# A change to a kernel

A Trainium2 kernel in raw Bass. Each change is traced through the code before it is run; then its result is given, and at the end why.

## The inputs

From the reference program:

~~~python
D_MODEL = 2048
BATCH = 1
SEQ = 128
DEPTH = 1
DEC_BATCH = 1
DEC_SEQ = 256
PAST_LEN = 128
GRID_W = 64
HEAD_DIM = 128
D_MIX = D_MODEL
D_ATTN = D_MIX // 2
D_CONV = D_MIX - D_ATTN
N_HEADS = D_ATTN // HEAD_DIM
N_KV_HEADS = 2
GQA_GROUP = N_HEADS // N_KV_HEADS
D_KV = N_KV_HEADS * HEAD_DIM
CONV_WIDTH = 3
N_EXPERTS = 16
EC_CAPACITY_FACTOR = 2
D_FF_EXPERT = D_MODEL // 2
Q_BLOCK = 128
ROPE_THETA = 10000.0
RMS_EPS = 1e-6
D_IN_PROJ = D_ATTN + 2 * D_KV + 3 * D_CONV
N_MOD = 6
kernel_name = "hybrid_attn_shortconv_ec_moe_dit_step"
_drawn_inputs = setup_inputs
def setup_inputs(seed: int = 0) -> dict:
    key = jax.random.key(seed)
    ks = jax.random.split(key, 24)
    f32 = jnp.float32
    nrm = lambda k, shape, s: jax.random.normal(k, shape, f32) * s
    d_in_s = D_MODEL ** -0.5
    return {
        "x_prompt": nrm(ks[0], (BATCH, SEQ, D_MODEL), 1.0),
        "x_sample": nrm(ks[1], (DEC_BATCH, DEC_SEQ, D_MODEL), 1.0),
        "cache_k": nrm(ks[2], (DEC_BATCH, DEPTH, PAST_LEN, N_KV_HEADS, HEAD_DIM), 1.0),
        "cache_v": nrm(ks[3], (DEC_BATCH, DEPTH, PAST_LEN, N_KV_HEADS, HEAD_DIM), 1.0),
        "c": nrm(ks[4], (DEC_BATCH, D_MODEL), 1.0),
        "c_ctx": nrm(ks[5], (D_MODEL,), 1.0),
        "w_ada": nrm(ks[6], (DEPTH, D_MODEL, N_MOD * D_MODEL), 0.5 * d_in_s),
        "b_ada": nrm(ks[7], (DEPTH, N_MOD * D_MODEL), 0.02),
        "g_norm1": 1.0 + nrm(ks[8], (DEPTH, D_MODEL), 0.02),
        "w_in": nrm(ks[9], (DEPTH, D_MODEL, D_IN_PROJ), d_in_s),
        "g_q": 1.0 + nrm(ks[10], (DEPTH, HEAD_DIM), 0.02),
        "g_k": 1.0 + nrm(ks[11], (DEPTH, HEAD_DIM), 0.02),
        "conv_w": nrm(ks[12], (DEPTH, CONV_WIDTH, D_CONV), CONV_WIDTH ** -0.5),
        "g_attn_out": 1.0 + nrm(ks[13], (DEPTH, D_ATTN), 0.02),
        "g_conv_out": 1.0 + nrm(ks[14], (DEPTH, D_CONV), 0.02),
        "w_out": nrm(ks[15], (DEPTH, D_MIX, D_MODEL), D_MIX ** -0.5),
        "g_norm2": 1.0 + nrm(ks[16], (DEPTH, D_MODEL), 0.02),
        "w_router": nrm(ks[17], (DEPTH, D_MODEL, N_EXPERTS), d_in_s),
        "w_gate": nrm(ks[18], (DEPTH, N_EXPERTS, D_MODEL, D_FF_EXPERT), d_in_s),
        "w_up": nrm(ks[19], (DEPTH, N_EXPERTS, D_MODEL, D_FF_EXPERT), d_in_s),
        "w_down": nrm(ks[20], (DEPTH, N_EXPERTS, D_FF_EXPERT, D_MODEL), D_FF_EXPERT ** -0.5),
    }
def setup_inputs(seed=0):
    import zlib
    import numpy as np
    out = dict(_drawn_inputs(seed))
    spreads = {}
    factors = {'g_norm1': 2.997, 'g_q': 8.0, 'g_attn_out': 8.0, 'g_conv_out': 8.0, 'g_norm2': 8.0}
    for name, (base, spread) in spreads.items():
        noise = np.random.default_rng([zlib.crc32(name.encode()), seed]).standard_normal(out[name].shape)
        drawn = base * np.exp(spread * noise) if base else spread * noise
        out[name] = __import__('jax').numpy.asarray(drawn.astype(out[name].dtype))
    for name, factor in factors.items():
        out[name] = (out[name] * factor).astype(out[name].dtype)
    return out
~~~

## The kernel

This version passes the check below. Parts that the changes do not touch are left out, as marked.

~~~python
from contextlib import ExitStack
import numpy as np
import concourse.bass as bass
from concourse import mybir
F32 = mybir.dt.float32
F32R = mybir.dt.float32r
ALU = mybir.AluOpType
ACT = mybir.ActivationFunctionType
AX_X = mybir.AxisListType.X
P = 128
D = 2048
KC = D // P
T_CTX, T_LAT = 128, 256
T = T_CTX + T_LAT
NT = T // P
HD = 128
NH, NKV = 8, 2
GROUP = NH // NKV
D_ATTN = NH * HD
D_CONV = D - D_ATTN
AC = D_ATTN // P
CCH = D_CONV // P
D_KV = NKV * HD
N_MOD = 6
NE = 16
FF = D // 2
FC = FF // P
# ... lines 28 to 30 left out
ES = 64
# ... lines 32 to 36 left out
SLOT = 4096
BLK = 512
UC = 256
# ... lines 40 to 43 left out
COLS = [(0, T_CTX), (T_CTX, T)]
STREAM = [2, 4, 5]
HERE = 4
# ... lines 47 to 53 stand in the diff
ADDED = range(HERE, KC)
ADDS_AT = {s: 2 for s in (3, 4, 5, 7, 8, 9, 10, 11, 12, 13, 14)} | {s: 1 for s in (2, 15)}
USES_3 = 2 * KC + HERE + 1
ADA_USES = USES_3 + 1
BLOCKS = [(0, 768), (768, 768), (1536, 512)]
A_BUFS, B_BUFS = 8, 9
PIECES = [(0, (k,)) for k in range(KC)] + [(1, (k,)) for k in range(KC)] + [(2, (2 * n, 2 * n + 1)) for n in range(KC // 2)]
PIECE_ENDS = [KC, 2 * KC, 2 * KC + KC // 2]
PIECE_SEM = [k % A_BUFS for k in range(KC)] + [k % B_BUFS for k in range(KC)] + 2 * [7, 8, 0, 1]
PIECE_FREE = [max(k - A_BUFS + 1, 0) for k in range(KC)] + [9, 10, 11, 12, 13, 14, 15, 16, 16] + [KC + k - B_BUFS + 1 for k in range(B_BUFS, KC)] + \
# ... lines 64 to 68 left out
U_Q = 8
ATT = 2
CTX_UNITS = NH // 2
# ... lines 72 to 78 left out
MATS = [("g", 0), ("u", 0), ("g", 1), ("d", 0), ("u", 1), ("d", 1)]
PER_PAIR = 2 * len(MATS)
RING = 8
WIDE = RING // 2
LAST = PER_PAIR * (PAIRS - 1)
FIRST_BANKS = [1, 2, 5, 6]
LAST_MATS = [("g", 0), ("u", 0), ("g", 1), ("u", 1)]
TAIL = [(0, 512), (512, 512), (1024, 512), (1536, 256), (1792, 256)]
TAIL_BANKS = [2, 3]
SEND_BANKS = [[4, 5, 6], [7, 0, 1]]
RES_BANKS = [1, 5, 6, 7]
ROW_SENDS = [(c, t) for c in (0, 2, 1, 3) for t in range(NT)]
ROW_BANKS = [4, 5, 6, 7, 4, 5, 6, 7, 4, 5, 7, 0]
# ... lines 92 to 98 stand in the diff
          g_attn_out, g_conv_out, w_out, g_norm2, w_router, w_gate, w_up, w_down, consts,
          y_prompt, y_sample, state_k, state_v):
    with ExitStack() as ctx:
        def sb(name, shape):
            return ctx.enter_context(nc.sbuf_tensor(name, shape, F32))
        def sem(name):
            return ctx.enter_context(nc.semaphore(name))
# ... lines 106 to 108 left out
        ring = sb("ring", [P, RING, SLOT])
# ... lines 110 to 114 left out
        def parts_at(name, n, at):
            return nc.alloc_sbuf_tensor_at(name, [P, n], F32R, offset=at)
# ... lines 117 to 124 left out
        def w_part(u, part):
            o = (u % PARTS * 2 + part) * UNIT
# ... lines 127 to 136 left out
        q_rows = mix[:, AC * T:AC * T + NT * D_ATTN].rearrange("p (n d) -> p n d", n=NT)
        qT = mixT[:, 0:AC, :]
        at = [0]
        def piece(n):
            at[0] += n
            assert at[0] <= KC * T
            return hid[:, at[0] - n:at[0]]
        kv_flat = piece(NT * 2 * D_KV)
        kv_rows = kv_flat.rearrange("p (n d) -> p n d", n=NT)
        kT = piece(NKV * 512).rearrange("p (h t) -> p h t", h=NKV)
        kc = piece(D_KV)
        vc = piece(D_KV)
        assert at[0] == AC * T
# ... lines 150 to 154 left out
        tmp = hid[:, at[0] - 2 * T - 3 * T_LAT:at[0]]
        gqk = piece(2 * HD)
        at[0] = cu_at = KC * T - 3 * T
# ... lines 158 to 170 left out
        in_parts = [ring[:, 4 + at // SLOT:7, :].rearrange("p s n -> p (s n)")[:, at % SLOT:at % SLOT + b_width]
                    for at in (own, own + b_width, KC * T + own, KC * T + own + b_width)]
# ... lines 173 to 181 left out
        added_up = [ring[:, 6, 0:D], ring[:, 6, D:2 * D]]
        added_up_3 = [res[:, 0:D], res[:, D:2 * D]]
# ... lines 184 to 243 left out
        bank = [psum[:, i, :] for i in range(8)]
# ... lines 245 to 250 left out
        hi_ready, lo_ready, unit_used = sem("hi_ready"), sem("lo_ready"), sem("unit_used")
        h_hi, h_parts_ready = sem("h_hi"), sem("h_parts_ready")
        normed, mix_hi = sem("normed"), sem("mix_hi")
        ada_landed = [sem("ada_landed0"), sem("ada_landed1")]
        ada_free = sem("ada_free")
        ones_set, add_done = sem("ones_set"), sem("add_done")
        x_saved, x_back, chunk_in, add_done_3 = sem("x_saved"), sem("x_back"), sem("chunk_in"), sem("add_done_3")
        moe_landed = [sem(f"moe_landed{n}") for n in range(WIDE)]
        tail_landed = [[sem(f"tail_landed{n}_{half}") for half in range(2)] for n in range(len(TAIL))]
        moe_used, half_used = sem("moe_used"), sem("half_used")
        vec_turned, vec_ready, cond_ready = sem("vec_turned"), sem("vec_ready"), sem("cond_ready")
        x_turned, x_out_dve, x_out_act = sem("x_turned"), sem("x_out_dve"), sem("x_out_act")
        sq_ready, sq_added, sums_done = sem("sq_ready"), sem("sq_added"), sem("sums_done")
# ... lines 264 to 276 left out
        vecs_in, perm_moved, perm_ready, padded = sem("vecs_in"), sem("perm_moved"), sem("perm_ready"), sem("padded")
        router_ready = sem("router_ready")
        logits_done, logits_out, logits_turned, shifted, exp2_done, aff_ready = sem("logits_done"), sem("logits_out"), sem("logits_turned"), sem("shifted"), sem("exp2_done"), sem("aff_ready")
# ... lines 280 to 285 stand in the diff
        y_out, y_last, sent, added = sem("y_out"), sem("y_last"), sem("sent"), sem("added")
        last_out = sem("last_out")
        res_turned, res_out, g2_set, g2_turned, g2_out = sem("res_turned"), sem("res_out"), sem("g2_set"), sem("g2_turned"), sem("g2_out")
# ... lines 289 to 299 left out
        o_b = D_ATTN + 2 * D_KV
        o_c, o_u = o_b + D_CONV, o_b + 2 * D_CONV
        U_QKV = 2 * o_b // UC
        U_CONV = 2 * 3 * D_CONV // UC
        U_OUT = 2 * D // UC
        U_ALL = U_QKV + U_CONV + U_OUT
        OUT_UNITS = [(0, 0), (1, 0), (0, 1), (1, 1)] + [(b, half) for b in range(2, U_OUT // 2) for half in range(2)]
        DRAINED = [[], [], [0], [1, 2], [3]] + [[s - 1] for s in range(5, U_OUT + 1)]
        def tail_slot(b, e):
            width = TAIL[b][1]
            flat = ring[:, WIDE_AT[min(b, WIDE - 1)]:WIDE_AT[min(b, WIDE - 1)] + 2, :].rearrange("p s n -> p (s n)")
            at = e * FC * width + (SLOT if b == WIDE else 0)
            return flat[:, at:at + FC * width].rearrange("p (f n) -> p f n", f=FC)
# ... lines 313 to 321 left out
        def _(sp):
            for n in range(NT):
                src = x_prompt[0] if n == 0 else x_sample[0, (n - 1) * P:n * P, :]
                sp.dma_start(x_rows[:, n, :], src).then_inc(x_in[n], 16)
            def piece_load(n):
                b, ks = PIECES[n]
                col, width = BLOCKS[b]
                if PIECE_FREE[n]:
                    sp.wait_ge(w_used, PIECE_FREE[n])
                if b < 2:
                    src = ada_rows[ks[0] * P:(ks[0] + 1) * P, 0:2 * D].rearrange("p (m n) -> p m n", m=2)[:, :, col:col + width]
                    sp.dma_start(piece_buf(n).rearrange("p (m n) -> p m n", m=2), src).then_inc(piece_in[PIECE_SEM[n]], 16)
                else:
                    for m in range(2):
                        src = ada_rows[ks[0] * P:(ks[-1] + 1) * P, m * D + col:m * D + col + width].rearrange("(k p) n -> p k n", p=P)
                        dst = piece_buf(n)[:, m * len(ks) * width:(m + 1) * len(ks) * width]
                        sp.dma_start(dst.rearrange("p (k n) -> p k n", n=width), src).then_inc(piece_in[PIECE_SEM[n]], 16)
            def unit_start(u, more=0):
                if u >= RAW:
                    sp.wait_ge(lo_ready, more + (u - RAW + 1))
            def unit_load(u, src, half, col, more=0):
                unit_start(u, more)
                sp.dma_start(raw_unit(u).rearrange("p (k n) -> p k n", n=UC), src[:, 8 * half:8 * half + 8, bass.ds(col, UC)])\
                    .then_inc(raw_landed[u % RAW], 16)
            def wide_load(u, k, n, col, width):
                unit_start(u)
                sp.dma_start(raw_unit(u).rearrange("p (k n) -> p k n", k=n), in_rows[:, k:k + n, col:col + width])\
                    .then_inc(raw_landed[u % RAW], 16)
            for what in START_LOADS:
                if what in range(len(PIECES)):
                    piece_load(what)
# ... lines 353 to 363 stand in the diff
                    for n in range(2):
                        sp.dma_start(perm_raw[64 * (j % 2):64 * (j % 2) + 64, m - 3, n, 8 * (j // 2):8 * (j // 2) + 8],
                                     mod_rows[0][32 * j + n:32 * j + n + 1, :]).then_inc(perm_moved, 16)
            def chunk_load(k):
                if k:
                    sp.wait_ge(add_done_3, 2 * k)
                else:
                    sp.wait_ge(x_saved, 16)
                sp.dma_start(chunk_3, ada_rows[k * P:(k + 1) * P, 3 * D:4 * D]).then_inc(chunk_in, 16)
            for s in range(U_CONV + U_OUT):
                if s < U_CONV:
                    unit_load(U_QKV + s, in_rows, s % 2, s // 6 * UC + (o_u, o_c, o_b)[s % 6 // 2])
                else:
                    b, half = OUT_UNITS[s - U_CONV]
                    unit_load(U_QKV + s, out_rows, half, b * UC)
                if s == CONV_ADDS[0]:
# ... lines 380 to 392 stand in the diff
                    src = down_rows[bass.ds(pair * 2 * FF + e * FF + part * BLK, BLK), :].rearrange("(p j) n -> p j n", j=4)
                else:
                    src = (gate_rows if what == "g" else up_rows)[bass.ds(pair * 2 * D + e * D + part * 1024, 1024), :]\
                        .rearrange("(p k) n -> p k n", k=8)
# ... lines 397 to 403 stand in the diff
                src = down_rows[first:first + BLK, col:col + width].rearrange("(p j) n -> p j n", j=4)
                sp.dma_start(tail_slot(b, e)[:, 4 * half:4 * half + 4, :], src).then_inc(tail_landed[b][half], 16)
            sp.wait_ge(unit_used, U_QKV + U_CONV)
            def first_load(slot):
                q = WIDE_AT.index(slot // 2 * 2)
                src = (up_rows if slot % 2 else gate_rows)[q // 2 * 1024:(q // 2 + 1) * 1024, :].rearrange("(p k) n -> p k n", k=8)
                dst = ring[:, slot, :].rearrange("p (k n) -> p k n", k=4)
                sp.dma_start(dst, src[:, q % 2 * 4:q % 2 * 4 + 4, :]).then_inc(moe_landed[q], 16)
            for slot in FIRST_LOADS:
                if slot == 7:
                    sp.wait_ge(add_done, 2 * len(ADDED))
                if slot == 6:
                    sp.wait_ge(ada_free, 2 + ADA_USES)
                if slot == 0:
                    sp.wait_ge(lo_ready, U_ALL)
                if slot == 1:
                    sp.wait_ge(unit_used, U_ALL - 1)
                if slot == 2:
                    sp.wait_ge(unit_used, U_ALL)
# ... lines 423 to 431 stand in the diff
                sp.wait_ge(moe_used, j + 1)
                expert_load((j + WIDE) // PER_PAIR, (j + WIDE) % PER_PAIR)
            with sp.Fori(1, PAIRS - 1) as i:
                for j in range(PER_PAIR):
                    sp.wait_ge(moe_used, PER_PAIR * i + (j + 1))
                    expert_load(i + (j + WIDE) // PER_PAIR, (j + WIDE) % PER_PAIR)
            for j in range(WIDE):
                sp.wait_ge(moe_used, LAST + j + 1)
                expert_load(PAIRS - 1, j + WIDE, mats=LAST_MATS)
            for b in range(len(TAIL)):
                sp.wait_ge(moe_used, LAST + min(WIDE + b + 1, 2 * WIDE))
# ... lines 443 to 445 left out
            for b, (col, width) in enumerate(TAIL):
                cols = slice(col, col + width)
                sp.wait_ge(last_out, NT * (b + 1))
                sp.dma_start(y_prompt[0, :, cols], y_rows[:, 0, cols]).then_inc(y_stored, 16)
                sp.dma_start(y_sample[0, :, cols].rearrange("(n p) d -> p n d", p=P), y_rows[:, 1:NT, cols]).then_inc(y_stored, 16)
            sp.wait_ge(y_stored, 16 * 2 * len(TAIL))
        @block.gpsimd
        def _(pool):
            nc.gpsimd.memset(ones, 1.0).then_inc(ada_free, 1)
            nc.gpsimd.memset(cond, 0.0).then_inc(ada_free, 1)
# ... lines 456 to 459 left out
            def ada_load(m, k, j, added=False):
                if added:
                    pool.wait_ge(add_done, 2 * (k - 2 - ADDED[0]) + 2)
                else:
                    pool.wait_ge(ada_free, k + (KC * STREAM.index(m) + 1))
# ... lines 465 to 474 left out
        def _(pe):
# ... lines 476 to 478 left out
            def turn_groups(groups, src, banks, done, free):
                for g in groups:
                    free(g)
                    for j in range(4):
                        last = nc.tensor.transpose(banks[g % len(banks)][:, j * P:(j + 1) * P], src(g, j), ident[:, :])
                    last.then_inc(done, 1)
# ... lines 485 to 489 left out
            turn_groups(range(12), lambda g, j: x_rows[:, g // 4, (g % 4 * 4 + j) * P:(g % 4 * 4 + j + 1) * P],
# ... lines 491 to 494 left out
            def ada(out, k, weights, first):
                for j in range(4):
                    last = mm(out[32 * j:32 * j + 32, :], cond[:, k, :], weights[:, j * BLK:(j + 1) * BLK], first, k == KC - 1)
                return last
            def turn_mod(out, rows):
                for j in range(4):
                    last = nc.tensor.transpose(out[:, j * P:(j + 1) * P], rows[:, j * P:(j + 1) * P], ident[:, :])
                last.then_inc(mod_turned, 1)
            pe.wait_ge(cond_ready, 1)
            def piece(n):
# ... lines 505 to 507 left out
                for kk, k in enumerate(ks):
                    for j in range(4):
                        at = (j // 2 * len(ks) + kk) * width + j % 2 * width // 2
                        last = mm(bank[0][32 * j:32 * j + 32, 0:width // 2], cond[:, k, :], piece_buf(n)[:, at:at + width // 2], k == 0, k == KC - 1)
# ... lines 512 to 517 left out
            for n in range(PIECE_ENDS[0]):
                piece(n)
                if n == KC // 2 - 1:
                    pe.wait_ge(ada_free, 2)
# ... lines 522 to 524 left out
            def event(m, k):
                i = STREAM.index(m)
                if k < KC:
                    t = KC * i + k
                    if k == 0 and i:
                        pe.wait_ge(mod_read, i)
                    pe.wait_ge(ada_landed[t % 2], 16 * (t // 2 + 1))
                    ada(bank[0], k, ada_buf[t % 2], k == 0).then_inc(ada_free, 1)
                else:
                    pe.wait_ge(mod_rows_out, i + 1)
                    turn_mod(bank[0], mod_rows[0])
            def partition_sums(out, sums, first):
                for n in range(2):
                    for j in range(4):
                        last = mm(out[32 * j:32 * j + 32, :], add_rows_of[:, 1 - n:33 - n], sums[n][:, j * BLK:(j + 1) * BLK], first and n == 0, n == 1)
                last.then_inc(ada_free, 1)
            THREE = ((0, 0), (0, 1), (1, 0))
            def weights_tile(u, kk, j, part):
                return w_part(u, part)[:, kk * UC + j * P:kk * UC + (j + 1) * P]
            def events(place):
                for m, k in EVENT_SETS[place]:
                    event(m, k)
            for k in range(KC):
# ... lines 548 to 551 left out
                for t in range(NT):
                    for half in range(2):
                        for wp, hh in THREE:
                            o = k % 2 * D_ATTN + half * BLK
# ... lines 556 to 567 left out
            for u in range(U_Q, U_QKV):
                pe.wait_ge(lo_ready, u + 1)
                for kk in range(4):
                    k = 4 * (u - U_Q) + kk
                    for t in range(NT):
                        if k == 0:
                            pe.wait_ge(qkv_out, 4 + t)
                        for wp, hh in THREE:
                            last = mm(bank[4 + t][:, :], hp[:, hh, k, t * P:(t + 1) * P], w_part(u, wp)[:, kk * BLK:(kk + 1) * BLK],
# ... lines 577 to 579 left out
                    if kk == 3:
                        last.then_inc(unit_used, 1)
                    if (u - U_Q, kk) in SETS_KV:
                        events(len(SETS_Q) + SETS_KV.index((u - U_Q, kk)))
# ... lines 584 to 599 left out
            def unit(n):
# ... lines 601 to 603 left out
                v = [kv_rows[:, t, D_KV + kv * HD:D_KV + (kv + 1) * HD] for t in range(NT)]
# ... lines 605 to 634 left out
            def half_chunk(u, j, half, values, ready=None, out=None):
                out = out or 1 + j
                for kk in range(8):
                    k = 8 * half + kk
                    if ready:
                        ready(k)
                    for wp, hh in THREE:
                        last = mm(bank[out][:, 0:T], weights_tile(u, kk, j, wp), values(hh, k),
                                  k == 0 and wp + hh == 0, k == KC - 1 and wp == 1)
                return last
            for s in range(U_CONV):
                u, g = U_QKV + s, s // 2 * 2
# ... lines 647 to 655 left out
                if s in SETS_CONV:
                    events(SETS_CONV[s])
                if s == CONV_SUMS:
                    pe.wait_ge(ones_set, 3)
                    pe.wait_ge(add_done_3, 2 * KC)
                    pe.wait_ge(o_out, ATT_UNITS)
                    partition_sums(bank[7], added_up_3, True)
                if s == CONV_SUMS + 1:
                    pe.wait_ge(mod_rows_out, ORDER.index(3) + 1)
                    turn_mod(bank[7], mod_rows[0])
                if 0 <= s - ATT < NT:
                    turn_qk(s - ATT)
                if 0 <= s - ATT - 3 < ATT_UNITS:
# ... lines 669 to 680 left out
            for n in range(4):
                b, half = OUT_UNITS[n]
                u = U_QKV + U_CONV + n
# ... lines 684 to 695 left out
            def out_half(b, half):
                u = U_QKV + U_CONV + 2 * b + half
# ... lines 698 to 706 left out
            def router(chunks):
                for k in chunks:
                    j = 32 * (k % 4)
                    pe.wait_ge(x1_ready, k + 1)
                    for n, (lo, hi) in enumerate(COLS):
                        last = mm(bank[5 + n][j:j + NE, lo:hi], wr_gain3[n][:, k, :], xT[:, k, lo:hi], k < 4, k >= KC - 4)
# ... lines 713 to 722 left out
            def sums(squares, n):
# ... lines 724 to 728 left out
            sums(ssum2, 0)
            router(range(KC - 1, KC)).then_inc(logits_done, 1)
            pe.wait_ge(sq2_ready, KC)
            sums(sq2[1], 1).then_inc(sums_done, 1)
# ... lines 733 to 736 left out
            rows_banks = [bank[n] for n in ROWS_BANKS]
            def rows_free(g):
                if g >= len(rows_banks):
# ... lines 740 to 751 stand in the diff
            pe.wait_ge(rank_ready, 1)
            for h in range(2):
                last = nc.tensor.transpose(bank[2][:, h * RT:(h + 1) * RT], rank[:, h * P:(h + 1) * P], ident[0:RT, 0:RT])
            last.then_inc(rank_turned, 1)
            def gather_rows(out, q, kks):
                for kk in kks:
                    k = 4 * q + kk
                    for t in range(NT):
                        last = mm(out[:, kk * PW:(kk + 1) * PW], h2_rows[:, t, k * P:(k + 1) * P],
# ... lines 761 to 765 left out
                pe.wait_ge(pick_ready, i + 1)
                for q in range(4):
                    gather_quarter(q)
# ... lines 769 to 779 stand in the diff
                                  xs[:, k, e * ES:(e + 1) * ES], ring[:, slot + at, off:off + BLK], k == 0, k == KC - 1)
                return last
            def down(slot, e, part):
                for j in range(4):
                    rows = actT[:, j * P + part * ES:j * P + (part + 1) * ES]
                    for c in range(4):
                        row = ES * (c % 2 ^ e)
                        off = j % 2 * D + c * BLK
                        last = mm(bank[2 + c // 2][row:row + ES, :], rows, ring[:, slot + j // 2, off:off + BLK],
                                  part == 0 and j == 0, part == 1 and j == 3)
                return last
            def down_tail(b, out):
                width = TAIL[b][1]
                for f in range(FC):
                    if f % 4 == 0:
                        pe.wait_ge(tail_landed[b][f // 4], 32)
                    for e, rows in enumerate((actT, actT1)):
                        o = (f % 4) * P + (f // 4) * ES
                        last = mm(out[ES * e:ES * e + ES, 0:width], rows[:, o:o + ES], tail_slot(b, e)[:, f, :], f == 0, f == FC - 1)
# ... lines 799 to 810 left out
            def turn_res(groups):
                turn_groups(groups, rows_src, [bank[n] for n in RES_BANKS], res_turned, res_free)
            def send_rows(sends):
                for n in sends:
# ... lines 815 to 818 left out
                    rows = pickT[c % 2][:, t * P:(t + 1) * P]
                    mm(bank[ROW_BANKS[n]][:, :], rows, row_block(y_hi, c), True, False)
                    mm(bank[ROW_BANKS[n]][:, :], rows, row_block(y_lo, c), False, True).then_inc(row_sent, 1)
            def landed(i, q):
                pe.wait_ge(moe_landed[q % WIDE], 48 * i + 16 * (q // WIDE + 3))
# ... lines 824 to 826 left out
                    for t in range(NT):
                        last = nc.tensor.transpose(bank[2 + n][:, t * P:(t + 1) * P], give[:, t, n * ES:n * ES + P], ident[:, :])
                    last.then_inc(give_turned, 1)
# ... lines 830 to 845 stand in the diff
                        pe.wait_ge(mod_rows_out, N_MOD - 2)
                        turn_mod(bank[2], act)
                    up_or_gate(WIDE_AT[q], "u", 0, q // 2, q % 2, 3, 1).then_inc(moe_used, 1)
            def round_of(i, first=False, last_pair=False, turns_res=False):
                mats = LAST_MATS if last_pair else MATS
                if first:
# ... lines 852 to 855 left out
                for q in range(WIDE if first else 0, 2 * len(mats)):
                    what, e = mats[q // 2]
                    part, slot = q % 2, WIDE_AT[q % WIDE]
                    if part == 0 and what == "g":
# ... lines 860 to 862 left out
                    if part == 0 and what == "u":
                        pe.wait_ge(act_ready, 2 * i + e)
                    if part == 0 and what == "d":
# ... lines 866 to 868 left out
                        if not first:
                            pe.wait_ge(added, 16 * i)
                        if e or not first:
# ... lines 872 to 877 stand in the diff
                        for sub in range(2):
                            last = up_or_gate(slot, what, e, part, sub, 0, sub)
# ... lines 880 to 894 left out
                    if last_pair and q == 1:
                        pe.wait_ge(g2_set, 1)
                        pe.wait_ge(res_out, 12)
                        turn_groups(range(4), lambda g, j: g2_cols[:, 4 * g + j, :], bank[4:8], g2_turned, lambda g: None)
# ... lines 899 to 914 left out
            def send_last(b):
                first, width = TAIL[b]
# ... lines 917 to 921 left out
                for t in range(NT):
                    out, rows = bank[SEND_BANKS[b % 2][t]][:, 0:width], pickT[0][:, t * P:(t + 1) * P]
                    mm(out, rows, y_hi[:, first:first + width], True, False)
                    mm(out, rows, y_lo[:, first:first + width], False, True).then_inc(sent, 1)
            pe.wait_ge(rows_out, 12)
            pe.wait_ge(pick_ready, 1)
            round_of(0, first=True)
# ... lines 929 to 932 left out
            for what, b in TAIL_ORDER:
                if what == "s":
# ... lines 935 to 938 left out
        def _(act_e):
# ... lines 940 to 943 left out
            for src, row, n in ((c, V_C, 16), (c_ctx.rearrange("(a d) -> a d", a=1), V_CTX, 16), (g_norm1, V_G1, 16),
                                (g_norm2, V_G2, 16), (g_attn_out, V_GA, AC), (g_conv_out, V_GC, CCH)):
                a.dma_start(vec_rows[row:row + n, :], src[0].rearrange("(k p) -> k p", p=P)).then_inc(small_in, 16)
# ... lines 947 to 950 left out
            for g in range(1, 12, 2):
                a.wait_ge(x_turned, g + 1)
                t, kk = g // 4, g % 4 * 4
                copy(xT[:, kk:kk + 4, t * P:(t + 1) * P], bank[4 + g % 4][:, :].rearrange("p (j t) -> p j t", j=4))\
                    .then_inc(x_out_act, 1)
            a.wait_ge(vec_ready, 1)
            a.wait_ge(ada_free, 2)
# ... lines 958 to 976 left out
            def h_block(b, first, more):
                first_k, end_k = BLOCKS[b][0] // P, sum(BLOCKS[b]) // P
                a.wait_ge(gains_ready, b + 1)
                for k in range(first_k + 1, end_k, 2):
                    for n, (lo, hi) in enumerate(COLS):
                        last = nc.scalar.activation(xhatT[:, k, lo:hi], xhatT[:, k, lo:hi], ACT.Identity,
# ... lines 983 to 988 left out
                    if k == first:
# ... lines 990 to 1009 left out
            for n in range(2 * NT):
                if n < 2 * NT - 1:
                    a.wait_ge(qkv_acc, n + 1)
                else:
                    a.wait_ge(unit_used, U_Q)
                copy(q_rows[:, n // 2, n % 2 * BLK:(n % 2 + 1) * BLK], bank[1 + n][:, :]).then_inc(qkv_out, 1)
            for u in range(U_Q, U_QKV):
                hi_part(u + 1)
                root(stat[:, 0:2 * NT])
            for t in range(NT):
                if t < NT - 1:
                    a.wait_ge(qkv_acc, 2 * NT + t)
                else:
                    a.wait_ge(unit_used, U_QKV)
# ... lines 1024 to 1029 left out
            for s in range(U_CONV + 1):
                hi_part(U_QKV + s + 1)
                if s == 0:
                    root(stat[:, 0:2 * NT])
                if s == 1:
                    a.wait_ge(qk_ready, 5)
                    a.wait_ge(qkv_out, 3 * NT)
                    a.dma_start(state_k[0, 0].rearrange("s h d -> s (h d)"), kv_rows[:, 0, 0:D_KV]).then_inc(state_out, 16)
                    a.dma_start(state_v[0, 0].rearrange("s h d -> s (h d)"), kv_rows[:, 0, D_KV:2 * D_KV]).then_inc(state_out, 16)
# ... lines 1039 to 1049 left out
                if 0 <= n < ATT_UNITS:
# ... lines 1051 to 1053 left out
                    for i in range(2):
                        src = bank[3][:, i * P:(i + 1) * P] if n < CTX_UNITS else bank[3 + i][:, 0:3 * P]
# ... lines 1056 to 1110 left out
            def rows_copy_out(groups):
                for g in groups:
                    a.wait_ge(rows_turned, g + 1)
                    part, half = g // NT // 2, g // NT % 2
# ... lines 1115 to 1121 left out
            def silu(i, e, first):
                if first and e == 0:
                    a.wait_ge(half_used, WIDE)
# ... lines 1125 to 1164 left out
            for b, (first, width) in enumerate(TAIL):
                a.wait_ge(tail_y, b + 1)
                copy(y_hi[:, first:first + width], y_all[:, first:first + width]).then_inc(tail_hi, 1)
        @block.vector
        def _(v):
# ... lines 1170 to 1172 left out
            for g in range(0, 12, 2):
                v.wait_ge(x_turned, g + 1)
                t, kk = g // 4, g % 4 * 4
# ... lines 1176 to 1188 left out
            def invert_root(out, sums, n, done=None):
                roots[0] += 1
                ts(out, sums, 1.0 / n, EPS, ALU.mult, ALU.add).then_inc(var_ready, 1)
# ... lines 1192 to 1194 left out
                else:
                    nc.vector.reciprocal(out, out).then_inc(done, 1)
                    v.wait_ge(done, 1)
# ... lines 1198 to 1206 left out
            def mod_out(m):
                done = ORDER.index(m) + 1
                v.wait_ge(mod_turned, done)
                src = bank[{3: 7, 5: 2}.get(m, 0)][:, :].rearrange("p (c j n) -> p j c n", c=4, j=4)
# ... lines 1211 to 1214 left out
                v.wait_ge(mod_read, done)
            def gains(which, scale_m, row, chunks, done):
                lo, hi = chunks
                stt(gain[:, which, lo:hi, :], mod3[:, scale_m * KC + lo:scale_m * KC + hi, :], 1.0,
                    vecT[:, row + lo:row + hi].unsqueeze(2).to_broadcast([P, hi - lo, 2]), ALU.add, ALU.mult).then_inc(gains_ready, 1)
                v.wait_ge(gains_ready, done)
            def h_even(k):
                for n, (lo, hi) in enumerate(COLS):
                    last = ts(xhatT[:, k, lo:hi], xhatT[:, k, lo:hi], gain[:, 0, k, n:n + 1], mod3[:, k, n:n + 1], ALU.mult, ALU.add)
                last.then_inc(h_dve, 1)
            def h_block(b, first, more):
# ... lines 1226 to 1231 left out
                src = bank[7][:, 0:width // 2].rearrange("p (i j c) -> p j i c", i=half, j=4)
                for m in range(2):
                    at = m * KC + first_k
                    last = tt(mod3[:, at:at + 2 * half, :].rearrange("p (h i) n -> p h i n", h=2), src[:, 2 * m:2 * m + 2, :, 0:2],
                              biasT[:, at:at + 2 * half].rearrange("p (h i) -> p h i", h=2).unsqueeze(3).to_broadcast([P, 2, half, 2]), ALU.add)
# ... lines 1237 to 1239 left out
                for k in range(first_k, end_k, 2):
                    if k + 2 < end_k:
                        h_even(k + 2)
                    for kk in (k, k + 1):
                        v.wait_ge(h_hi, kk + 1)
                        tt(hp[:, 1, kk, :], xhatT[:, kk, :], hp[:, 0, kk, :].bitcast(F32), ALU.subtract).then_inc(h_parts_ready, 1)
                    if k == first:
# ... lines 1247 to 1257 left out
            def prep(b):
                src, g0 = (q_rows[:, :, b * UC:(b + 1) * UC], 0) if b < 4 else (kv_rows[:, :, 0:D_KV], HD)
                rows = src.rearrange("p t (h d) -> p t h d", d=HD)
# ... lines 1261 to 1265 left out
                sums = stat[:, 0:2 * NT]
                ch.link(tt(squares, rows, rows, ALU.mult))
                ch.link(nc.vector.tensor_reduce(sums.rearrange("p (t h) -> p t h", t=NT), squares, AX_X, ALU.add))
                invert_root(sums, sums, HD)
                ch.link(tt(rows, rows, sums.rearrange("p (t h) -> p t h", t=NT).unsqueeze(3).to_broadcast(shape), ALU.mult))
                ch.link(tt(rows, rows, gqk[:, g0:g0 + HD].unsqueeze(1).unsqueeze(1).to_broadcast(shape), ALU.mult))
                table = rope.rearrange("p (t x) -> p t x", t=NT - 1)
                four = [P, NT - 1, 2, 32]
                for axis in range(2):
                    x1, x2 = (rows[:, 1:NT, :, 64 * axis + 32 * n:64 * axis + 32 * n + 32] for n in range(2))
# ... lines 1276 to 1287 left out
            def after_events(place):
                for m, k in EVENT_SETS[place]:
                    if k == KC - 1:
                        v.wait_ge(ada_free, 2 + KC * (STREAM.index(m) + 1))
# ... lines 1292 to 1294 left out
            def chunk_add(k):
                v.wait_ge(chunk_in, 16 * (k + 1))
                if k == 0:
                    v.wait_ge(x_saved, 16)
                for n in range(2):
                    if k == 0:
                        ts(added_up_3[n], chunk_3, cond[:, k, n:n + 1], None, ALU.mult).then_inc(add_done_3, 1)
                    else:
                        v.wait_ge(add_done_3, 2 * k + n - 1)
                        stt(added_up_3[n], chunk_3, cond[:, k, n:n + 1], added_up_3[n], ALU.mult, ALU.add).then_inc(add_done_3, 1)
            for n in range(U_QKV - U_Q):
                lo_part(U_Q + n + 1)
                prep(n)
            def taps(m):
# ... lines 1309 to 1312 left out
                for lo, hi in COLS:
                    last = stt(cv[:, lo + 1:hi], cu[:, j, lo:hi - 1], tap[0], cv[:, lo + 1:hi], ALU.mult, ALU.add)
                ch.link(last)
                for lo, hi in COLS:
                    last = stt(cv[:, lo:hi - 1], cu[:, j, lo + 1:hi], tap[2], cv[:, lo:hi - 1], ALU.mult, ALU.add)
                ch.link(last)
            def conv_chunk(b, j):
                src = bank[1 + j][:, 0:T]
                if j == 0:
                    v.wait_ge(conv_acc, b + 1)
                else:
                    v.wait_ge(unit_used, U_QKV + 2 * b + 2)
                if b % 3 == 0:
                    copy(cu[:, j, :], src).then_inc(conv_out, 1)
                elif b % 3 == 1:
                    v.wait_ge(conv_out, 2 * b + j - 1)
                    tt(cu[:, j, :], src, cu[:, j, :], ALU.mult).then_inc(conv_out, 1)
                else:
                    m = b // 3 * 2 + j
                    tt(mixT[:, AC + m, :], src, cv, ALU.mult).then_inc(conv_out, 1)
# ... lines 1333 to 1349 left out
            for s in range(U_CONV + 1):
# ... lines 1351 to 1365 left out
                    ts(stat[:, 12:14], stat[:, 10:12], -SCALE, None, ALU.mult).then_inc(max_ready, 1)
                if s < U_CONV:
                    lo_part(U_QKV + s + 1)
                    if s - 1 in SETS_CONV:
                        after_events(SETS_CONV[s - 1])
                    if s == CONV_SUMS + 1:
                        v.wait_ge(ada_free, 2 + USES_3)
                        v.wait_ge(perm_moved, 16 * 8)
                        copy(mod_rows[0], bank[7][:, :]).then_inc(mod_rows_out, 1)
                    if s == CONV_SUMS + 2:
                        mod_out(3)
                if s == 0:
                    prep(4)
# ... lines 1379 to 1407 left out
                if s == ATT_END + 1:
                    v.wait_ge(sums_done, 2)
                    invert_root(ssum[0], bank[3][:, 0:T], D_ATTN)
# ... lines 1411 to 1422 left out
            lo_part(U_QKV + U_CONV + 1)
            v.wait_ge(sums_done, 3)
            invert_root(ssum[1], bank[4][:, 0:T], D_CONV)
            for k in range(CCH):
# ... lines 1427 to 1430 left out
                if k == 2:
                    lo_part(U_QKV + U_CONV + 2)
            mix_lo(KC - 1)
            ch.link(nc.vector.memset(ssum2, 0.0))
            v.wait_ge(x_back, 16)
            def x1_chunk(c):
                if c % 2 == 0:
                    v.wait_ge(out_acc, c // 2 + 1)
                else:
                    v.wait_ge(unit_used, U_QKV + U_CONV + (3 + c // 2 if c < 4 else c + 1))
                src = bank[FIRST_BANKS[c] if c < 4 else 1 + c % 2]
                for n, (lo, hi) in enumerate(COLS):
                    last = stt(xT[:, c, lo:hi], src[:, lo:hi], mod3[:, 2 * KC + c, n:n + 1], xT[:, c, lo:hi],
# ... lines 1444 to 1468 left out
            def ada_add(count):
                for i in range(adds[0], adds[0] + count):
# ... lines 1471 to 1473 left out
                    if i < 2:
                        v.wait_ge(unit_used, U_QKV + U_CONV)
                        ts(added_up[n], ada_buf[t % 2], cond[:, k, n:n + 1], None, ALU.mult).then_inc(add_done, 1)
                    else:
                        v.wait_ge(add_done, i - 1)
                        stt(added_up[n], ada_buf[t % 2], cond[:, k, n:n + 1], added_up[n], ALU.mult, ALU.add).then_inc(add_done, 1)
                adds[0] += count
            for s in range(1, U_OUT + 1):
# ... lines 1482 to 1486 left out
                if 1 < s < U_OUT - 1:
                    lo_part(U_QKV + U_CONV + s + 1)
# ... lines 1489 to 1528 left out
            for cap, rows in ((CAP_CTX, RT), (CAP_LAT - CAP_CTX, NE)):
# ... lines 1530 to 1558 left out
            def xs_out(i, quarters):
                v.wait_ge(perm_ready, 1)
                for q in quarters:
                    v.wait_ge(gathered, 4 * i + (q + 1))
                    src = bank[4 + q][:, :].rearrange("p (k e s) -> p k e s", k=4, e=2)
                    dst = xs[:, 4 * q:4 * q + 4, :].rearrange("p k (e s) -> p k e s", e=2)
                    for n, (lo, hi) in enumerate(((0, CAP_CTX), (CAP_CTX, ES))):
                        scale = perm_raw[:, 1, n, 4 * q:4 * q + 4].unsqueeze(2).unsqueeze(3).to_broadcast([P, 4, 2, hi - lo])
                        tt(dst[:, :, :, lo:hi], src[:, :, :, lo:hi], scale, ALU.mult).then_inc(xs_scaled, 1)
# ... lines 1568 to 1572 left out
            def first_rows(gathered_in, kks, done):
                lo_k, hi_k = kks[0], kks[-1] + 1
                v.wait_ge(perm_ready, 1)
                v.wait_ge(done, 1)
                src = gathered_in[:, :].rearrange("p (k e s) -> p k e s", k=4, e=2)
                dst = xs[:, 0:4, :].rearrange("p k (e s) -> p k e s", e=2)
# ... lines 1579 to 1590 left out
            def product(i, e, done):
                v.wait_ge(sil_ready, 2 * i + (e + 1))
                v.wait_ge(moe_used, PER_PAIR * i + done)
# ... lines 1594 to 1623 left out
            v.wait_ge(ada_free, 2 + ADA_USES)
# ... lines 1625 to 1637 left out
            for c in range(4):
                v.wait_ge(g2_out, c + 1)
                rows = row_block(y_all, c)
                tt(rows, rows, g2_slots[:, c * BLK:(c + 1) * BLK], ALU.mult).then_inc(y_scaled, 1)
# ... lines 1642 to 1644 left out
            def add_rows(sends):
                for n in sends:
                    c, t = ROW_SENDS[n]
                    v.wait_ge(row_sent, n + 1)
                    rows = y_rows[:, t, c * BLK:(c + 1) * BLK]
                    tt(rows, bank[ROW_BANKS[n]][:, :], rows, ALU.add).then_inc(row_added, 1)
# ... lines 1651 to 1660 left out
            def y_tail(b):
                first, width = TAIL[b]
# ... lines 1663 to 1667 left out
            def result(b):
                first, width = TAIL[b]
                for t in range(NT):
                    v.wait_ge(sent, 16 * (PAIRS - 2) + NT * b + t + 1)
                    rows = y_rows[:, t, first:first + width]
                    tt(rows, bank[SEND_BANKS[b % 2][t]][:, 0:width], rows, ALU.add).then_inc(last_out, 1)
# ... lines 1674 to 1678 left out
def constants():
# ... lines 1680 to 1686 left out
    for n in range(T_LAT // P):
        rows = ang[n * P:(n + 1) * P]
# ... lines 1689 to 1711 left out
~~~

## The check

Each version is built for the chip and then run in the instruction-level simulator with its race detector on. The run must end, and the outputs must be finite and agree with the reference within bounds. A version can fail by a data race, a semaphore race, a deadlock, NaN or inf, wrong values, a read of memory that it has not written, or a refusal by the build. The simulator fills memory that was never written with NaN and refuses most reads of bytes that still belong to an earlier tile.

## Change 1, to the kernel above

~~~diff
--- before.py
+++ after.py
@@ -47,7 +47,7 @@
 EVENT_SETS = [[(m, k) for k in range(first, min(first + 2, KC + 1))] for m in STREAM for first in range(0, KC + 1 if m < N_MOD - 1 else HERE, 2)]
 SETS_Q = [(12, 2), (14, 2)]
 SETS_KV = [(0, 1), (1, 3), (3, 1)]
-SETS_CONV = {s: 5 + s for s in range(13)} | {14: 18, 16: 19}
+SETS_CONV = {0: 5, 1: 6, 2: 7, 3: 8} | {4 + 2 * n: 9 + n for n in range(8)} | {19: 17, 21: 18, 23: 19}
 ORDER = [2, 4, 3, 5]
 CONV_ADDS = [1, 2, 3, 4, 5, 7, 8, 9, 10, 11, 13, 14, 15, 16, 17, 19]
 CONV_SUMS = 21
@@ -92,7 +92,7 @@
 ROWS_LATE = 9
 TAIL_ORDER = [("d", 0), ("d", 1), ("s", 0), ("d", 2), ("s", 1), ("d", 3), ("s", 2), ("s", 3), ("d", 4), ("s", 4)]
 WIDE_AT = [4, 0, 2, 6]
-FIRST_LOADS = [4, 5, 7, 0, 1, 2, 3, 6]
+FIRST_LOADS = [4, 5, 0, 1, 7, 2, 3, 6]
 HALF_FIRST = WIDE
 ROWS_BANKS = [7, 1, 2, 5, 6]
 def build(nc, x_prompt, x_sample, cache_k, cache_v, c, c_ctx, w_ada, b_ada, g_norm1, w_in, g_q, g_k, conv_w,
@@ -280,6 +280,7 @@
         aff_turned, rank_ready, rank_turned = sem("aff_turned"), sem("rank_ready"), sem("rank_turned")
         rows_turned, rows_out = sem("rows_turned"), sem("rows_out")
         first_gathered, first_xs = sem("first_gathered"), sem("first_xs")
+        first_used, first_landed = sem("first_used"), sem("first_landed")
         pick_ready, gathered, xs_ready, xs_scaled = sem("pick_ready"), sem("gathered"), sem("xs_ready"), sem("xs_scaled")
         give_ready, give_turned, giveT_ready = sem("give_ready"), sem("give_turned"), sem("giveT_ready")
         sil_ready, act_ready, act_turned, actT_ready = sem("sil_ready"), sem("act_ready"), sem("act_turned"), sem("actT_ready")
@@ -353,11 +354,11 @@
                 else:
                     u = int(what[1:])
                     wide_load(u, 2 * u, 2, 0, D_ATTN)
+            for u in range(U_Q, U_QKV):
+                wide_load(u, 4 * (u - U_Q), 4, D_ATTN, 2 * D_KV)
             sp.wait_ge(x_out_dve, 6)
             sp.wait_ge(x_out_act, 6)
             sp.dma_start(x_copy, res[:, :]).then_inc(x_saved, 16)
-            for u in range(U_Q, U_QKV):
-                wide_load(u, 4 * (u - U_Q), 4, D_ATTN, 2 * D_KV)
             def perm_move(m):
                 sp.wait_ge(mod_rows_out, ORDER.index(m) + 1)
                 for j in range(4):
@@ -380,13 +381,13 @@
                     chunk_load(0)
                 if s - 4 in CONV_ADDS[:-1]:
                     chunk_load(CONV_ADDS.index(s - 4) + 1)
-                if s - 4 == 12:
+                if s - 4 == 19:
                     perm_move(4)
                 if s - 4 == CONV_SUMS + 1:
                     sp.wait_ge(ada_free, 2 + USES_3)
                     sp.dma_start(res[:, :], x_copy).then_inc(x_back, 16)
                     perm_move(3)
-            def expert_load(pair, q, sub=None, mats=MATS):
+            def expert_load(pair, q, sub=None, mats=MATS, quarter=None):
                 what, e = mats[q // 2]
                 part, slot = q % 2, WIDE_AT[q % WIDE]
                 if what == "d":
@@ -397,7 +398,9 @@
                 rows = src.shape[1]
                 dst = ring[:, slot:slot + 2, :].rearrange("p s n -> p (s n)").rearrange("p (k n) -> p k n", k=rows)
                 lo, hi = (0, rows) if sub is None else (sub * rows // 2, (sub + 1) * rows // 2)
-                sp.dma_start(dst[:, lo:hi, :], src[:, lo:hi, :]).then_inc(moe_landed[q % WIDE], 16)
+                if quarter is not None:
+                    lo, hi = quarter * rows // 4, (quarter + 1) * rows // 4
+                sp.dma_start(dst[:, lo:hi, :], src[:, lo:hi, :]).then_inc(first_landed if quarter == 0 else moe_landed[q % WIDE], 16)
             def tail_load(b, half, e):
                 col, width = TAIL[b]
                 first = (PAIRS - 1) * 2 * FF + e * FF + half * BLK
@@ -423,9 +426,14 @@
                 if slot == 3:
                     sp.wait_ge(sums_done, 4)
                 first_load(slot)
+            sp.wait_ge(first_used, 1)
+            expert_load(0, WIDE, quarter=0)
             for j in range(HALF_FIRST):
                 sp.wait_ge(half_used, j + 1)
-                expert_load(0, j + WIDE, 0)
+                if j == 0:
+                    expert_load(0, WIDE, quarter=1)
+                else:
+                    expert_load(0, j + WIDE, 0)
                 sp.wait_ge(moe_used, j + 1)
                 expert_load(0, j + WIDE, 1)
             for j in range(HALF_FIRST, PER_PAIR):
@@ -740,12 +748,12 @@
                     pe.wait_ge(rows_out, g - len(rows_banks) + 1)
             def rows_src(g, j):
                 return xT[:, g // NT * 4 + j, g % NT * P:(g % NT + 1) * P]
-            turn_groups(range(3), rows_src, rows_banks, rows_turned, rows_free)
+            turn_groups(range(5), rows_src, rows_banks, rows_turned, rows_free)
             pe.wait_ge(aff_ready, 1)
             for h in range(2):
                 last = nc.tensor.transpose(bank[3][0:RT, h * P:(h + 1) * P], aff2[:, h, :], ident[:, :])
             last.then_inc(aff_turned, 1)
-            turn_groups(range(3, 12), rows_src, rows_banks, rows_turned, rows_free)
+            turn_groups(range(5, 12), rows_src, rows_banks, rows_turned, rows_free)
             pe.wait_ge(add_done, 2 * len(ADDED))
             partition_sums(bank[0], added_up, False)
             pe.wait_ge(rows_out, 8)
@@ -769,11 +777,9 @@
             def send_chunk(k, b):
                 n, o = k // 4 % 2, k // 8 * BLK + k % 4 * P
                 mm(bank[b][:, 0:T], y_sb[n][:, o:o + P], giveT[n], True, True).then_inc(sent, 1)
-            def up_or_gate(slot, what, e, part, sub, gate_bank, at, rows_ready=None):
-                for kk in range(4 * sub, 4 * sub + 4):
+            def up_or_gate(slot, what, e, part, sub, gate_bank, at, kks=range(4)):
+                for kk in (4 * sub + n for n in kks):
                     k = 8 * part + kk
-                    if rows_ready:
-                        rows_ready(kk)
                     for half in range(2):
                         off = kk % 4 * FF + half * BLK
                         last = mm(bank[gate_bank if what == "g" else 1][ES * half:ES * half + ES, :],
@@ -830,16 +836,16 @@
             def first_quarters():
                 gather_rows(bank[4], 0, range(2)).then_inc(first_gathered, 1)
                 gather_rows(bank[1], 0, range(2, 4)).then_inc(gathered, 1)
-                def first_ready(kk):
-                    if kk == 0:
+                for q in range(WIDE):
+                    pe.wait_ge(moe_landed[q], 32)
+                    if q == 0:
                         pe.wait_ge(first_xs, 1)
-                    if kk == 2:
+                        up_or_gate(WIDE_AT[q], "g", 0, 0, 0, 3, 0, range(2)).then_inc(first_used, 1)
                         pe.wait_ge(xs_ready, 1)
-                for q in range(WIDE):
-                    if q:
+                        up_or_gate(WIDE_AT[q], "g", 0, 0, 0, 3, 0, range(2, 4)).then_inc(half_used, 1)
+                    else:
                         pe.wait_ge(xs_ready, q + 1)
-                    pe.wait_ge(moe_landed[q], 32)
-                    up_or_gate(WIDE_AT[q], "g", 0, q // 2, q % 2, 3, 0, first_ready if q == 0 else None).then_inc(half_used, 1)
+                        up_or_gate(WIDE_AT[q], "g", 0, q // 2, q % 2, 3, 0).then_inc(half_used, 1)
                     if q + 1 < WIDE:
                         gather_quarter(q + 1)
                     if q == 0:
@@ -872,6 +878,8 @@
                             pe.wait_ge(y_out, 2 * i + e)
                         turn_act(i, e)
                     landed(i, q)
+                    if first and q == WIDE:
+                        pe.wait_ge(first_landed, 16)
                     if what == "d":
                         last = down(slot, e, part)
                     else:
~~~

### Trace

1. The diff by hunk.
- `SETS_CONV`: event sets 5 to 19 move to later conv steps. Touches bank 0, `ada_landed`, `ada_free`, `mod_rows_out`.
- `FIRST_LOADS`: slot 7 moves behind slots 0 and 1.
- New semaphores `first_used`, `first_landed`.
- SP: the four K/V `wide_load` calls move ahead of the `x_copy` save.
- SP: `perm_move(4)` moves from `s - 4 == 12` to `s - 4 == 19`.
- `expert_load` gains `quarter`; quarter 0 increments `first_landed`.
- The first reload (q = 4) is cut into quarter 0, quarter 1 and half 1.
- `turn_groups` splits at 5 instead of 3, around `aff_ready`.
- `up_or_gate` takes `kks`; `first_quarters` splits q = 0 by it and increments `first_used`.
- `round_of` waits `first_landed` 16 at q = 4.

2. Event sets. `EVENT_SETS` walks m in [2, 4, 5]. For m = 2 and m = 4, `first` runs 0, 2, ..., 16, nine sets each. For m = 5 the range stops at HERE = 4, two sets. That is 20 sets: 0 to 8 for m = 2, 9 to 17 for m = 4, set 18 = (5,0),(5,1), set 19 = (5,2),(5,3). Q takes sets 0 and 1, and KV takes 2, 3 and 4. The new map has 0:5, 1:6, 2:7, 3:8, then 4:9, 6:10, 8:11, 10:12, 12:13, 14:14, 16:15, 18:16, then 19:17, 21:18, 23:19. U_CONV = 2*3*1024/256 = 24, so s = 23 is the last step. Every set is issued once and in order, so none is lost.

3. Is the row turn of m = 4 still fed? Set 16 holds (4,14),(4,15) at PE s = 18. DVE at s = 19 runs `after_events(SETS_CONV[18])` and waits `ada_free` 2 + 16*2 = 34, which is the two memsets plus 32 events. PE at s = 19 runs (4,16) and waits `mod_rows_out` 2. DVE's `lo_part(U_QKV + 20)` stands ahead of that wait, so PE can reach it. The old map had the same adjacency at 11 and 12. No circle shows here.

4. `perm_move(4)` is issued at SP s = 23 and waits `mod_rows_out` 2, given at DVE s = 19. DVE at s = 22 needs `perm_moved` 16*8 = 128, and `perm_move` issues 4*2 = 8 transfers of 16. `unit_start` at SP s = 23 waits `lo_ready` U_QKV + 24 - RAW. RAW's line is left out; any value of 1 or more asks at most U_QKV + 23, which is `lo_part(U_QKV + 22)`, issued by DVE at s = 21 ahead of the `perm_moved` wait. This closes.

5. Do the m = 5 events still agree with counts that others wait on? USES_3 = 2*16 + 4 + 1 = 37, meaning 32 events of m = 2 and 4, four events of m = 5, and one partition sum. DVE at s == CONV_SUMS + 1 = 22 executes `v.wait_ge(ada_free, 2 + USES_3)`, which is 39, and only then `copy(mod_rows[0], bank[7][:, :]).then_inc(mod_rows_out, 1)`.
PE's increments up to that point are as follows.
- Memsets on the pool: 2.
- m = 2 and m = 4, complete by s = 18: 32, total 34.
- (4,16) at s = 19 is `turn_mod`, which increments `mod_turned` only. Total 34.
- s = 21: `events(18)` runs (5,0) and (5,1), total 36; then `partition_sums(bank[7], added_up_3, True)` gives total 37.
- s = 22: no set is mapped to 22. Total 37.
- s = 23: `events(19)` runs (5,2) and (5,3), which would make 39.
So DVE's wait for 39 needs PE to pass s = 22.

6. Can PE pass s = 22? At `if s == CONV_SUMS + 1:` PE executes `pe.wait_ge(mod_rows_out, ORDER.index(3) + 1)`. ORDER = [2, 4, 3, 5], so that is 3. Increments one and two are the rows of m = 2 and m = 4; the third is the DVE copy of step 5. DVE waits for 39 with 37 given, and PE waits for 3 with 2 given. The missing two increments stand later in PE's own program, and the missing third stands later in DVE's.

7. Could another source raise either semaphore? The printed `ada_free` increments are the pool memsets, `event` and `partition_sums`. The other partition sum, on `added_up`, comes after the out projection on PE, still later; ADA_USES = USES_3 + 1 counts it. The printed `mod_rows_out` waits use exactly N_MOD - 2 = 4 rows, with row set four (m = 5) after that last sum. In the old map set 19 stood at s = 16, before CONV_SUMS = 21, so 39 was reached at s = 21. CONV_SUMS is unchanged. The circle is closed on every schedule.

8. Does PE arrive at s = 21 at all? (5,0) waits `mod_read` 2, from `mod_out(4)` in DVE's s = 20 place. `o_out` and `add_done_3` 32 do not depend on the moved sets in any printed line. SP stops at s - 4 = 22, on the same `ada_free` 39.

9. Moved K/V loads: SP now waits on `lo_ready` for u = 8 to 11 before saving x. The printed waiters on `x_saved` are `chunk_load(0)` and `chunk_add(0)`, both in the conv phase. Some DVE and ACT lines in the Q phase are left out, so nothing more can be read there.

10. Remaining places. For q = 4, `moe_landed[0]` receives 16 from quarter 1 and 16 from half 1 on top of 32, so 64, and `landed(0, 4)` asks 48*0 + 16*(1 + 3) = 64. Quarter 0 sits on its own semaphore, waited at 16. It overwrites rows 0 and 1 of slot 4, which `first_used` releases after kk = 0, 1; quarter 1 waits `half_used` 1. That agrees. Slot 7 still waits `add_done` 24 and slot 1 `unit_used` U_ALL - 1.

11. Groups 3 and 4 now write banks 5 and 6 before `aff_ready`. The router's logits were in those banks, and the wait on `logits_out` is in lines left out. This stays open, but it lies after the conv loop.

12. Weighing: the circle of steps 5 and 6 comes first and does not depend on timing. PE stands at conv step 22 for the third `mod_rows_out`, while DVE stands at the same step for two `ada_free` increments placed at PE's step 23. The open point of step 11 would be met only later. The forecast is that the run does not end.

Verdict before the run: it deadlocks (chance of passing: 3 in 100).

### Result

The version failed with a data race.

~~~text
RaceCondition: Single-core race (core 0)
WRITE(ring) without proper synchronization with prior op WRITE(ring) that updates ada_landed0 to 288, but this WRITE only waited on ada_landed0 >= 272. Both are SDMA packets (numbered per (queue, engine) ring, over the whole run, in the order their producers registered them): prior is packets on SWDGE queue 0 (qPoolDynamic) engines 0,1,2,3,4,5,6,7,8,9,10,11,12,13,14,15 (#34 on engine 0); current is packets on SWDGE queue 0 (qPoolDynamic) engines 0,1,2,3,4,5,6,7,8,9,10,11,12,13,14,15 (#36 on engine 0): same ring (engine 0), but no packet from #34 up to (not including) #36 carries DMB or WB, and [cut]
Prior Instruction I-591 :  PL DMACopy wait:S[ada_free]>=35 out=[dt.float32@ring_set+28672:[[32768, 128], [1, 2048]]] in=[dt.float32@in_w_ada_set+3155968:[[12288, 128], [1, 2048]]] queue=qPoolDynamic mode=Copy oob_is_err=True cce_op=AluOpType.bypass single_packet=False ant_dge_precooked=False  update:S[ada_landed0]+=16
Current Instruction I-595 :  PL DMACopy wait:S[ada_free]>=37 out=[dt.float32@ring_set+28672:[[32768, 128], [1, 2048]]] in=[dt.float32@in_w_ada_set+6301696:[[12288, 128], [1, 2048]]] queue=qPoolDynamic mode=Copy oob_is_err=True cce_op=AluOpType.bypass single_packet=False ant_dge_precooked=False  update:S[ada_landed0]+=16
~~~

## Trying a fix

The message has the load of (5, 4), I-595, overwriting the buffer of (5, 2), loaded by I-591, which raises `ada_landed0` to 288. I-595 waits for `ada_free` 37: two memsets plus events t = 0 to 34, the last being (5, 2). Change 1's `SETS_CONV` puts set 19 at s = 23, behind `partition_sums` at s = 21. That sum also raises `ada_free`: 2 + 32 + 2 + 1 = 37 before PE has waited for 288, so only 272 is known. The reason after "and" is cut. Step 5 has this count, and the circle of step 6 has the same root. While the sum raises `ada_free` and these counts stand, sets 18 and 19 must both precede it. Raising the pool's wait would leave that circle, so the map is mended: 18 at s = 20, 19 at s = 21, where `events` stands ahead of the sum.

~~~diff
--- before.py
+++ after.py
@@ -48,5 +48,5 @@
 SETS_Q = [(12, 2), (14, 2)]
 SETS_KV = [(0, 1), (1, 3), (3, 1)]
-SETS_CONV = {0: 5, 1: 6, 2: 7, 3: 8} | {4 + 2 * n: 9 + n for n in range(8)} | {19: 17, 21: 18, 23: 19}
+SETS_CONV = {0: 5, 1: 6, 2: 7, 3: 8} | {4 + 2 * n: 9 + n for n in range(8)} | {19: 17, 20: 18, 21: 19}
 ORDER = [2, 4, 3, 5]
 CONV_ADDS = [1, 2, 3, 4, 5, 7, 8, 9, 10, 11, 13, 14, 15, 16, 17, 19]
~~~

Event (5, 2) now gives count 37, (5, 3) gives 38 and the sum 39, so both the pool's waits and DVE's wait at s = 22 count what they mean. The new risk is (5, 0) one step behind (4, 16): it needs `mod_read` 2 from DVE's s = 20, behind `lo_part(U_QKV + 21)`. Sets 8 and 9 already stand that close. Groups 3 and 4 in banks 5 and 6 before `aff_ready` remain the main open point. Chance of passing: 82 in 100.

The patched version passed the check.

The run confirms that, with sets 18 and 19 ahead of the sum, the race is gone and conv step 22 is passed; the patched version was not run on a chip. It cures the fault: load (5, 4) now needs event (5, 2). It gives up two places of the spread: set 18 goes from s = 21 to 20, set 19 from 23 to 21. Placing `mod_read` 2 at DVE's s = 20 was a guess at left-out lines. No hunk was tested alone.

## Why change 1 failed

A wait for a count stands for the increments it means only if no other increment can fill that count in their place. Another increment is harmless when it is ordered after the wait, or after the increments that the wait counts. Here the threshold of load (5, 4) counts the two memsets and the events up to the last use of the buffer, and leaves out the partition sum. Before the change set 19 stood at s = 16, ahead of the sum. The Trainium skill's page "DMA: Bandwidth & Descriptors" says that one ring does not order two writes, so on a chip the loads of (5, 2) and (5, 4) may land in either order. Even when they land in ring order, (5, 4) can replace (5, 2) before its event has read it.

The trace in hindsight. Step 5 computed the deciding number but tested it only against DVE's wait for 39. It never put it against the Pool's `pool.wait_ge(ada_free, k + (KC * STREAM.index(m) + 1))`, which no step visits.

Step 12's "comes first and does not depend on timing" is false as an ordering: the early load is released by the sum at s = 21, before PE stands at s = 22 and the circle closes.

Step 1's "event sets 5 to 19 move to later conv steps" is also false: sets 5 to 9 stay at s = 0 to 4 in both maps, and only sets 10 to 19 move.

The circle of steps 5 and 6 recounts correctly. No run showed it, because the race stopped the failing version. The patched version lacks it, since the count is 39 once PE has passed s = 21. Step 11's open point does not appear as a fault: the patched version keeps `turn_groups(range(5), ...)` and passes.

To carry over. When a schedule table moves increments past another increment of the same counting semaphore, recompute every waiter's threshold in the new order, including the buffer-reuse waits of the loading queue, and rank the faults by which is reached first.
